# A change to a kernel

A Trainium2 kernel in Tile. Each change is traced through the code before it is run; then its result is given, and at the end why.

## The inputs

From the reference program:

~~~python
D_MODEL = 1024
BATCH = 1
SEQ = 1024
DEPTH = 1
CTX_LEN = 256
GRID_W = 64
CHUNK = 2 * GRID_W
ROWS_PER_CHUNK = CHUNK // GRID_W
D_SSM = D_MODEL // 2
SSM_GROUP = 16
N_SSM_GROUPS = D_SSM // SSM_GROUP
SSM_STATE = 64
D_SGU = D_MODEL // 2
N_SGU_GROUPS = 8
SGU_GROUP = D_SGU // N_SGU_GROUPS
D_IN = 2 * D_SSM + 3 * D_SGU + 2 * D_MODEL
DEEPNORM_ALPHA = (2.0 * DEPTH) ** 0.25
DEEPNORM_BETA = (8.0 * DEPTH) ** -0.25
LN_EPS = 1e-6
DT_MIN = 1e-3
DT_MAX = 1e-1
kernel_name = 'hybrid_s5_sgu_parallel_gated_prefix_dit'
~~~

## The kernel

This version passes the check below. Parts that the changes do not touch are left out, as marked.

~~~python
from contextlib import ExitStack
import concourse.bass as bass
import concourse.tile as tile
from concourse import mybir
from concourse._compat import with_exitstack
from concourse.masks import make_identity
F32 = mybir.dt.float32
F32R = mybir.dt.float32r
I32 = mybir.dt.int32
AF = mybir.ActivationFunctionType
OP = mybir.AluOpType
AX = mybir.AxisListType
D = 1024
# ... lines 14 to 19 stand in the diff
UB, ZB, ZA, GA, GB = 0, 4, 8, 12, 20
C_MOD, C_BLK, C_GLU, C_D, C_UA = 0, 16, 44, 48, 52
R_VB, R_LG, R_GATE, R_BO, R_OG, R_OB = 0, 512, 1536, 2560, 3584, 4608
@with_exitstack
def mixer_kernel(ctx: ExitStack, tc: tile.TileContext, a, out):
    nc = tc.nc
    V, S, Pl, PE = nc.vector, nc.scalar, nc.gpsimd, nc.tensor
# ... lines 27 to 111 stand in the diff
        S.activation(dh, src, AF.Identity, bias=mods[:, k, 0, n:n + 1], scale=mods[:, k, 1, n:n + 1])
        w = src.shape[-1]
        f = TMP("hf")
        V.tensor_scalar(f[:, :w], src, mods[:, k, 1, n:n + 1], mods[:, k, 0, n:n + 1], op0=OP.mult, op1=OP.add)
        Pl.tensor_tensor(dl, f[:, :w], dh.bitcast(F32), op=OP.subtract)
# ... lines 117 to 126 stand in the diff
        if hth[k] is None:
            hth[k] = G(f"hh{k}", dt=F32R)
            htl[k] = G(f"hl{k}", dt=F32R)
        p = BANK(f"pt{k}{hf}")
        for i in range(4):
# ... lines 132 to 180 stand in the diff
    cth = [G(f"ch{i}", (128, 4, 256), F32R) for i in range(2)]
    ctl = [G(f"cl{i}", (128, 4, 256), F32R) for i in range(2)]
    for k in range(8):
        p = BANK(f"pc{k}")
        for j in range(2):
            PE.transpose(p[:, j * 128:(j + 1) * 128], xc[j][:, k * 128:(k + 1) * 128], ident)
        modulate(cth[k // 4][:, k % 4, :], ctl[k // 4][:, k % 4, :], p[:, :256], k, 1)
# ... lines 188 to 228 stand in the diff
            ts(t2, t2, cst, None, OP.add, None)
        tt(o, t0, t0, OP.mult)
        tt(t2, t2, o, OP.mult)
        tt(t2, t2, t0, OP.add)
        ts(t2, t2, 1.0, None, OP.add, None)
        ts(t0, t1, 0.5, MAGIC, OP.mult, OP.add)
        ts(t0, t0, MAGIC, None, OP.subtract, None)
        tt(t1, t1, t0, OP.subtract)
        ts(i0, t0, 127.0, 8388608.0, OP.add, OP.mult)
        ts(i1, t1, 127.0, 8388608.0, OP.add, OP.mult)
        tt(t2, t2, i0.bitcast(F32), OP.mult)
        tt(o, t2, i1.bitcast(F32), OP.mult)
    dtt, mag, ang = r_[0], r_[1], r_[2]
    exp_(dtt, ldt, r_[3], r_[4], r_[5], dti[:, 0, :], dti[:, 1, :])
    tt(r_[6], lr, dtt, OP.mult)
    exp_(mag, r_[6], r_[3], r_[4], r_[5], dti[:, 2, :], dti[:, 3, :])
    tt(ang, li, dtt, OP.mult)
# ... lines 246 to 254 stand in the diff
    ts(sn, sn, -1.6666654611e-1, None, OP.add, None)
    tt(sn, sn, z, OP.mult)
    tt(sn, sn, w, OP.mult)
    tt(sn, sn, w, OP.add)
    ts(cs, z, 2.443315711809948e-5, -1.388731625493765e-3, OP.mult, OP.add)
    tt(cs, cs, z, OP.mult)
# ... lines 261 to 274 stand in the diff
    pw = G("pw", (128, 8, 2, 64))
    ar, ai = pw[:, 0, 0, :], pw[:, 0, 1, :]
    t0, t1 = r_[11], r_[12]
    tt(t0, cs, eve, OP.mult)
    tt(t1, sn, odd, OP.mult)
    tt(t0, t0, t1, OP.subtract)
    tt(ar, mag, t0, OP.mult)
    tt(t0, sn, eve, OP.mult)
    tt(t1, cs, odd, OP.mult)
    tt(t0, t0, t1, OP.add)
    tt(ai, mag, t0, OP.mult)
    den, nr, fr, fi = r_[0], r_[3], r_[13], r_[14]
    tt(t0, lr, lr, OP.mult)
    tt(t1, li, li, OP.mult)
    tt(den, t0, t1, OP.add)
    V.reciprocal(den, den)
    ts(nr, ar, 1.0, None, OP.subtract, None)
    tt(t0, nr, lr, OP.mult)
    tt(t1, ai, li, OP.mult)
    tt(t0, t0, t1, OP.add)
    tt(fr, t0, den, OP.mult)
    tt(t0, ai, lr, OP.mult)
# ... lines 297 to 364 stand in the diff
                p = BANK(f"pA{b}{d}{h}", (128, 4, 128))
# ... lines 366 to 432 stand in the diff
                for h in range(2):
# ... lines 434 to 515 stand in the diff
            for i in range(4):
                g = 4 * h + i
                PE.matmul(p[:, i, :], um[:, g, :], mt[:, g, :], start=True, stop=False)
                for d in range(2):
                    PE.matmul(p[:, i, :], zs[d][:, g, :], cas[d][:, g].rearrange("p i h -> p (i h)"),
                              start=False, stop=d == 1)
            S.activation(gtk[:, :, 64 * h:64 * h + 64].rearrange("p t (g h) -> p g t h", h=16),
                         p.rearrange("p g (t h) -> p g t h", h=16), AF.Gelu_apprx_tanh)
        g_ = G(f"gT{b}")
        for h in range(2):
            p = BANK(f"pg{b}{h}")
            for i in range(4):
                PE.transpose(p[:, 128 * i:128 * i + 128], gtk[:, 4 * h + i, :], ident)
# ... lines 529 to 632 stand in the diff
        V.scalar_tensor_tensor(xr, xr, ALPHA, gbo, op0=OP.mult, op1=OP.add)
        r = G(f"r{t}")
# ... lines 635 to 650 stand in the diff
        p = [BANK(f"po{t}{h}") for h in range(2)]
        for h in range(2):
            for k in range(8):
                out_mm(t, h, k, p[h])
        out_tile(t, p)
def _layout(i):
    import numpy as np
    f = {k: np.asarray(v) for k, v in i.items()}
    o = {}
    o["x"] = f["x"][0]
    o["cc"] = np.stack([f["c"][0], f["c_ctx"]], -1).reshape(8, 128, 2).transpose(1, 0, 2)
    o["ctx"] = f["ctx"][0]
    wm = f["w_mod"][0]
    o["wm"] = wm[:, :2048].reshape(8, 128, 2, 8, 128).transpose(3, 2, 1, 0, 4)
    o["w_gate"] = wm[:, 2048:].reshape(8, 128, 1024)
# ... lines 666 to 672 stand in the diff
    def colunits(w):
        return w.reshape(4, 128, -1, 256).transpose(2, 1, 0, 3)
    o["w_glu"] = colunits(f["glu_w"][0])
    o["w_a"] = colunits(f["w_branch_a"][0])
    o["w_b"] = colunits(f["w_branch_b"][0])
    o["w_out"] = f["w_out"][0].reshape(8, 128, 1024)
# ... lines 679 to 685 stand in the diff
    o["log_dt"] = f["ssm_log_dt"][0].reshape(64)
    for n in ("b_re", "b_im"):
        o[n] = f["ssm_" + n][0].reshape(64, 64, 16).transpose(1, 0, 2)
    for n in ("c_re", "c_im"):
        o[n] = f["ssm_" + n][0].reshape(64, 16, 64).transpose(2, 0, 1)
    o["wst"] = f["sgu_w"][0].transpose(2, 0, 1)
    o["sgu_b"] = f["sgu_b"][0].reshape(4, 2, 128).transpose(1, 0, 2).reshape(2, 512)
    return {k: np.ascontiguousarray(v) for k, v in o.items()}
def kernel(**inputs):
    import concourse.bacc as _bacc
    from concourse.bass_utils import run_bass_kernel_spmd as _run
    nc = _bacc.Bacc("TRN2", target_bir_lowering=False, num_devices=1)
    arrays = {"in_" + k: v for k, v in _layout(inputs).items()}
    args = {k[3:]: nc.dram_tensor(k, v.shape, F32, kind="ExternalInput").ap() for k, v in arrays.items()}
# ... lines 700 to 703 left out
    return r.results[0]["out_0"].reshape(1, 1024, 1024)
~~~

## The check

Each version is built for the chip and then run in the instruction-level simulator with its race detector on. The run must end, and the outputs must be finite and agree with the reference within bounds. A version can fail by a data race, a semaphore race, a deadlock, NaN or inf, wrong values, a read of memory that it has not written, or a refusal by the build. The simulator fills memory that was never written with NaN and refuses most reads of bytes that still belong to an earlier tile. Tile gives a tile its slot at its first write; tiles of one tag take their slots in the order in which the code first writes them, while other ready work may be reordered; a deadlock over slots is found when the kernel is built.

## Change 1, to the kernel above

~~~diff
--- before.py
+++ after.py
@@ -14,6 +14,7 @@
 T = 8
 NC_ = 128
 NX = 32
+NSLOT = 161
 ALPHA = 2.0 ** 0.25
 EPS = 1e-6
 MAGIC = 12582912.0
@@ -27,85 +28,105 @@
     sb = ctx.enter_context(tc.tile_pool(name="sb", bufs=1))
     psum = ctx.enter_context(tc.tile_pool(name="psum", bufs=8, space=bass.MemoryType.PSUM))
     dram = ctx.enter_context(tc.tile_pool(name="dram", bufs=1, space=bass.MemoryType.DRAM))
-    NG = 31
-    def G(name, shape=(128, 1024), dt=F32):
-        return sb.tile(list(shape), dt, name=name, tag="g", bufs=NG)
-    def BIG(name, shape, dt=F32):
-        return sb.tile(list(shape), dt, name=name, tag="v20", bufs=2)
-    def RAW(name, shape=(128, 1024)):
-        return sb.tile(list(shape), F32, name=name, tag="raw", bufs=2)
-    def W4(name, shape, dt=F32R):
-        return sb.tile(list(shape), dt, name=name, tag="wsp", bufs=4)
-    def TMP(name, shape=(128, 512), dt=F32):
-        return sb.tile(list(shape), dt, name=name, tag="tmp", bufs=5)
-    def ST(name, shape):
-        return sb.tile(list(shape), F32, name=name, tag="st", bufs=8)
+    def pool_of(tag, bufs, dshape, ddt=F32):
+        def make(name, shape=dshape, dt=ddt):
+            return sb.tile(list(shape), dt, name=name, tag=tag, bufs=bufs)
+        return make
+    G = pool_of("g", 27, (128, 1024))
+    BIG = pool_of("big", 1, (128, 2 * NSLOT * 32))
+    RAW = pool_of("raw", 3, (128, 1024))
+    WSP = pool_of("wsp", 6, (128, 1024), F32R)
+    TMP = pool_of("tmp", 4, (128, 512))
+    ROW = pool_of("row", 2, (128, 1280))
+    ST = pool_of("st", 12, (128, 12))
     def C(name, shape, dt=F32):
         return sb.tile(list(shape), dt, name=name)
     def BANK(name, shape=(128, 512)):
         return psum.tile(list(shape), F32, name=name, tag="b", bufs=8)
     def dma(o, i):
         nc.sync.dma_start(o, i)
-    def row_bcast(off, n, nparts=128):
-        r = a["rows"]
+    def row_bcast(name, off, n, nparts=128):
+        r = a[name]
         return bass.AP(tensor=r.tensor, offset=r.offset + off, ap=[[0, nparts], [1, n]])
-    nsplit = [0]
-    def split(hi, lo, src):
+    def split(hi, lo, src, eng=None):
         S.activation(hi, src, AF.Copy)
-        nsplit[0] += 1
-        V.tensor_tensor(lo, src, hi.bitcast(F32), op=OP.subtract)
-    def wload(name, ap, shape, scale=None):
-        raw = RAW(name + "r", shape)
-        dma(raw, ap)
-        if scale is not None:
-            V.tensor_tensor(raw, raw, scale, op=OP.mult)
-        hi = W4(name + "h", shape)
-        lo = W4(name + "l", shape)
-        split(hi, lo, raw)
-        return hi, lo
+        (eng or Pl).tensor_tensor(lo, src, hi.bitcast(F32), op=OP.subtract)
     def mm3(o, wh, wl, rh, rl, first, last):
         PE.matmul(o, wh, rh, start=first, stop=False)
-        PE.matmul(o, wh, rl, start=False, stop=False)
-        PE.matmul(o, wl, rh, start=False, stop=last)
+        PE.matmul(o, wl, rh, start=False, stop=False)
+        PE.matmul(o, wh, rl, start=False, stop=last)
+    jobs, loaded, emitted = [], {}, [0]
+    def job(key, ap, shape, eng=None):
+        jobs.append((key, ap, shape, eng))
+    def emit_load():
+        key, ap, shape, eng = jobs[emitted[0]]
+        emitted[0] += 1
+        raw = RAW("r_" + key, shape)
+        dma(raw, ap)
+        hi, lo = WSP("h_" + key, shape), WSP("l_" + key, shape)
+        split(hi, lo, raw, eng)
+        loaded[key] = (hi, lo)
+    def weights(key, ahead=2):
+        i = [j[0] for j in jobs].index(key)
+        while emitted[0] < min(i + 1 + ahead, len(jobs)):
+            emit_load()
+        return loaded[key]
+    for q in range(4):
+        job(f"vb{q}", a["w_vb"][q], (128, 2, 512))
+    for i in range(8):
+        job(f"blk{i}", a["w_blk"][i], (128, 8, 128))
+    for i in range(ZA, ZA + 4):
+        job(f"blk{i}", a["w_blk"][i], (128, 8, 128))
+    for j in range(2):
+        job(f"glu{j}", a["w_glu"][j], (128, 4, 256))
+    for g0, w in ((GA, "w_a"), (GB, "w_b")):
+        for i in range(8):
+            job(f"blk{g0 + i}", a["w_blk"][g0 + i], (128, 8, 128))
+            if i % 2 == 0:
+                job(f"{w}{i // 2}", a[w][i // 2], (128, 4, 256))
     cc = C("cc", [128, 8, 2])
     dma(cc, a["cc"])
+    wmt = {}
+    def load_wm(k):
+        for s in range(2):
+            w = WSP(f"wm{k}{s}", (128, 8, 128), F32)
+            dma(w, a["wm"][k, s])
+            wmt[k, s] = w
+    xv = a["x"].rearrange("(t p) d -> t p d", p=128)
+    xn = {}
+    def load_x(t):
+        xn[t] = G(f"x{t}")
+        dma(xn[t], xv[t])
+    load_wm(0)
     cols = C("cols", [128, 56])
     dma(cols, a["cols"])
+    for t in range(4):
+        load_x(t)
+    load_wm(1)
     ident = C("ident", [128, 128])
     make_identity(nc, ident)
-    sgn = C("sgn", [128, 1])
-    Pl.memset(sgn[0:64], 1.0)
-    Pl.memset(sgn[64:128], -1.0)
     half = C("half", [128, 1])
     Pl.memset(half, -0.5)
+    ones = C("ones", [128, 128])
+    Pl.memset(ones, 1.0)
     sc = C("sc", [128, 8, 2])
     S.activation(sc, cc, AF.Silu)
     V.tensor_scalar(cols[:, 8:16], cols[:, 8:16], 1.0, None, op0=OP.add)
     mods = C("mods", [128, 8, 2, 2])
     def moments(src, name):
-        w = src.shape[-1]
-        n = w // 512
-        st = ST(name + "s", [128, n, 6])
+        n = src.shape[-1] // 512
+        st = ST(name + "s")[:, :6 * n].rearrange("p (n s) -> p n s", n=n)
         for i in range(n):
             V.bn_stats(st[:, i, :], src[:, i * 512:(i + 1) * 512])
-        mv = ST(name + "m", [128, 2])
-        V.bn_aggr(mv, st)
-        rs = ST(name + "r", [128, 1])
-        V.tensor_scalar(rs, mv[:, 1:2], EPS, None, op0=OP.add)
-        Pl.tensor_tensor(rs, rs, half, op=OP.pow)
-        return mv, rs
+        mv = ST(name + "m")
+        V.bn_aggr(mv[:, 0:2], st)
+        V.tensor_scalar(mv[:, 2:3], mv[:, 1:2], EPS, None, op0=OP.add)
+        Pl.tensor_tensor(mv[:, 3:4], mv[:, 2:3], half, op=OP.pow)
+        return mv, mv[:, 0:1], mv[:, 3:4]
     def norm_rows(x, name):
-        mv, rs = moments(x, name)
-        nm = ST(name + "n", [128, 1])
-        V.scalar_tensor_tensor(nm, mv[:, 0:1], -1.0, rs, op0=OP.mult, op1=OP.mult)
-        S.activation(x, x, AF.Identity, bias=nm, scale=rs)
-    xv = a["x"].rearrange("(t p) d -> t p d", p=128)
-    xn = []
-    def load_x(t):
-        x = G(f"x{t}")
-        dma(x, xv[t])
-        norm_rows(x, f"lx{t}")
-        xn.append(x)
+        mv, mu, rs = moments(x, name)
+        V.scalar_tensor_tensor(mv[:, 4:5], mu, -1.0, rs, op0=OP.mult, op1=OP.mult)
+        S.activation(x, x, AF.Identity, bias=mv[:, 4:5], scale=rs)
     hth = [None] * 8
     htl = [None] * 8
     def modulate(dh, dl, src, k, n):
@@ -117,10 +138,8 @@
     def mod(k):
         pm = BANK(f"pm{k}")
         for s in range(2):
-            w = RAW(f"wm{k}{s}", (128, 8, 128))
-            dma(w, a["wm"][k, s])
             for q in range(8):
-                PE.matmul(pm[:, 2 * s:2 * s + 2], w[:, q, :], sc[:, q, :], start=q == 0, stop=q == 7)
+                PE.matmul(pm[:, 2 * s:2 * s + 2], wmt[k, s][:, q, :], sc[:, q, :], start=q == 0, stop=q == 7)
         V.tensor_tensor(mods[:, k], pm[:, 0:4].rearrange("p (s n) -> p s n", s=2),
                         cols[:, k:k + 9:8].unsqueeze(2).to_broadcast([128, 2, 2]), op=OP.add)
     def trans_h(k, hf):
@@ -132,49 +151,70 @@
             PE.transpose(p[:, i * 128:(i + 1) * 128], xn[4 * hf + i][:, k * 128:(k + 1) * 128], ident)
         sl = slice(hf * 512, hf * 512 + 512)
         modulate(hth[k][:, sl], htl[k][:, sl], p, k, 0)
-    uwh = BIG("uwh", [128, 4, 2, 512], F32R)
-    uwl = BIG("uwl", [128, 4, 2, 512], F32R)
+    uw = BIG("uw", (128, 2, 4, 2, 512), F32R)
     def load_uw(q):
         raw = RAW(f"uw{q}", (128, 2, 512))
         dma(raw, a["w_ua"][q])
-        split(uwh[:, q], uwl[:, q], raw)
+        split(uw[:, 0, q], uw[:, 1, q], raw)
+    def uwk(k, b):
+        bs = slice(128 * b, 128 * b + 128)
+        return uw[:, 0, k // 2, k % 2, bs], uw[:, 1, k // 2, k % 2, bs]
     acc = {}
     def ua_step(k, hf):
         sl = slice(hf * 512, hf * 512 + 512)
         for b in range(4):
             if k == 0:
                 acc[b] = BANK(f"pu{b}{hf}")
-            bs = slice(128 * b, 128 * b + 128)
-            mm3(acc[b], uwh[:, k // 2, k % 2, bs], uwl[:, k // 2, k % 2, bs], hth[k][:, sl], htl[k][:, sl],
-                k == 0, k == 7)
-    ud = dram.tile([4, 128, T, 160], F32, name="ud")
+            mm3(acc[b], *uwk(k, b), hth[k][:, sl], htl[k][:, sl], k == 0, k == 7)
+    ud = dram.tile([4, T, 128, 160], F32, name="ud")
     ut = []
     def ua_out(hf):
         for b in range(4):
             if hf == 0:
-                ut.append(G(f"ut{b}", (128, T, 128)))
+                ut.append(WSP(f"ut{b}", (128, T, 128), F32))
             S.activation(ut[b][:, :, 64 * hf:64 * hf + 64], acc[b].rearrange("p (c t) -> p t c", t=T),
                          AF.Identity, bias=cols[:, C_UA + b:C_UA + b + 1])
             if hf == 1:
-                dma(ud[b, :, :, 32:160], ut[b])
-    for t in range(4):
-        load_x(t)
+                dma(ud[b].rearrange("t p c -> p t c")[:, :, 32:160], ut[b])
+    lam = C("lam", [128, 2, 64])
+    ldt = C("ldt", [128, 64])
+    for t in range(2):
+        norm_rows(xn[t], f"lx{t}")
+    load_uw(0)
+    for t in range(2, 4):
+        norm_rows(xn[t], f"lx{t}")
+    mod(0)
+    trans_h(0, 0)
+    load_wm(2)
+    mod(1)
     for k in range(8):
-        mod(k)
-        if k % 2 == 0:
-            load_uw(k // 2)
-        trans_h(k, 0)
+        if k % 2 == 0 and k < 6:
+            load_uw(k // 2 + 1)
+        if k + 3 < 8:
+            load_wm(k + 3)
+        if k >= 3 and k < 7:
+            load_x(k + 1)
+            norm_rows(xn[k + 1], f"lx{k + 1}")
+        if k + 1 < 8:
+            trans_h(k + 1, 0)
+        if k + 2 < 8:
+            mod(k + 2)
         ua_step(k, 0)
-        if k >= 4:
-            load_x(k)
+        if k == 1:
+            for h in range(2):
+                dma(lam[64 * h:64 * h + 64], a["lam"])
+            dma(ldt, row_bcast("log_dt", 0, 64))
     ua_out(0)
+    trans_h(0, 1)
+    trans_h(1, 1)
     for k in range(8):
-        trans_h(k, 1)
+        if k + 2 < 8:
+            trans_h(k + 2, 1)
         ua_step(k, 1)
     ua_out(1)
     xc = []
     for j in range(2):
-        t = G(f"xc{j}")
+        t = RAW(f"xc{j}")
         dma(t, a["ctx"][128 * j:128 * j + 128])
         norm_rows(t, f"lc{j}")
         xc.append(t)
@@ -188,41 +228,28 @@
     uct = G("uct", (128, 4, T, 32))
     for b in range(4):
         p = BANK(f"pcu{b}")
-        bs = slice(128 * b, 128 * b + 128)
         for k in range(8):
-            mm3(p[:, :256], uwh[:, k // 2, k % 2, bs], uwl[:, k // 2, k % 2, bs],
-                cth[k // 4][:, k % 4, :], ctl[k // 4][:, k % 4, :], k == 0, k == 7)
+            mm3(p[:, :256], *uwk(k, b), cth[k // 4][:, k % 4, :], ctl[k // 4][:, k % 4, :], k == 0, k == 7)
         S.activation(uct[:, b], p[:, :256].rearrange("p (c t) -> p t c", t=T), AF.Identity,
                      bias=cols[:, C_UA + b:C_UA + b + 1])
-        dma(ud[b, :, :, 0:32], uct[:, b])
-    lam = C("lam", [128, 2, 64])
-    for h in range(2):
-        dma(lam[64 * h:64 * h + 64], a["lam"])
-    ldt = C("ldt", [128, 64])
-    dma(ldt, bass.AP(tensor=a["log_dt"].tensor, offset=a["log_dt"].offset, ap=[[0, 128], [1, 64]]))
-    xb, xbs, xcr, xci = (G(n, (128, 64, 16)) for n in ("xb", "xbs", "xcr", "xci"))
-    for top, bot, r, i in ((xb, xbs, "b_re", "b_im"), (xcr, xci, "c_re", "c_im")):
-        dma(top[0:64], a[r])
-        dma(top[64:128], a[i])
-        dma(bot[0:64], a[i])
-        dma(bot[64:128], a[r])
-    Pl.tensor_scalar(xcr[64:128], xcr[64:128], -1.0, None, op0=OP.mult)
+        dma(ud[b].rearrange("t p c -> p t c")[:, :, 0:32], uct[:, b])
     dt_ = G("disc", (128, 16, 64))
-    dti = G("disci", (128, 16, 64), I32)
-    E = V
+    dti = TMP("disci", (128, 4, 64), I32)
     def ts(o, i, s1, s2, o0, o1):
-        E.tensor_scalar(o, i, s1, s2, op0=o0, op1=o1) if o1 is not None else \
-            E.tensor_scalar(o, i, s1, None, op0=o0)
+        V.tensor_scalar(o, i, s1, s2, op0=o0, op1=o1) if o1 is not None else \
+            V.tensor_scalar(o, i, s1, None, op0=o0)
     def tt(o, x, y, op):
-        E.tensor_tensor(o, x, y, op=op)
+        V.tensor_tensor(o, x, y, op=op)
+    def stt(o, x, s, y):
+        V.scalar_tensor_tensor(o, x, s, y, op0=OP.mult, op1=OP.add)
     lr, li = lam[:, 0, :], lam[:, 1, :]
     r_ = [dt_[:, i, :] for i in range(16)]
     def exp_(o, x, t0, t1, t2, i0, i1):
         ts(t0, x, -150.0, 130.0, OP.max, OP.min)
         ts(t1, t0, 1.4426950408889634, MAGIC, OP.mult, OP.add)
         ts(t1, t1, MAGIC, None, OP.subtract, None)
-        V.scalar_tensor_tensor(t0, t1, -0.693359375, t0, op0=OP.mult, op1=OP.add)
-        V.scalar_tensor_tensor(t0, t1, 2.12194440e-4, t0, op0=OP.mult, op1=OP.add)
+        stt(t0, t1, -0.693359375, t0)
+        stt(t0, t1, 2.12194440e-4, t0)
         ts(t2, t0, 1.9875691500e-4, 1.3981999507e-3, OP.mult, OP.add)
         for cst in (8.3334519073e-3, 4.1665795894e-2, 1.6666665459e-1, 5.0000001201e-1):
             tt(t2, t2, t0, OP.mult)
@@ -246,9 +273,9 @@
     q, w, z, sn, cs, odd, eve, sg = (r_[i] for i in range(3, 11))
     ts(q, ang, 0.6366197723675814, MAGIC, OP.mult, OP.add)
     ts(q, q, MAGIC, None, OP.subtract, None)
-    V.scalar_tensor_tensor(w, q, -1.5703125, ang, op0=OP.mult, op1=OP.add)
-    V.scalar_tensor_tensor(w, q, -4.837512969970703125e-4, w, op0=OP.mult, op1=OP.add)
-    V.scalar_tensor_tensor(w, q, -7.54978995489188216e-8, w, op0=OP.mult, op1=OP.add)
+    stt(w, q, -1.5703125, ang)
+    stt(w, q, -4.837512969970703125e-4, w)
+    stt(w, q, -7.54978995489188216e-8, w)
     tt(z, w, w, OP.mult)
     ts(sn, z, -1.9515295891e-4, 8.3321608736e-3, OP.mult, OP.add)
     tt(sn, sn, z, OP.mult)
@@ -261,14 +288,14 @@
     ts(cs, cs, 4.166664568298827e-2, None, OP.add, None)
     tt(cs, cs, z, OP.mult)
     tt(cs, cs, z, OP.mult)
-    V.scalar_tensor_tensor(cs, z, -0.5, cs, op0=OP.mult, op1=OP.add)
+    stt(cs, z, -0.5, cs)
     ts(cs, cs, 1.0, None, OP.add, None)
     ts(odd, q, 0.25, 0.375, OP.mult, OP.subtract)
     ts(odd, odd, MAGIC, None, OP.add, None)
     ts(odd, odd, MAGIC, None, OP.subtract, None)
-    V.scalar_tensor_tensor(q, odd, -4.0, q, op0=OP.mult, op1=OP.add)
+    stt(q, odd, -4.0, q)
     ts(sg, q, 2.0, None, OP.is_ge, None)
-    V.scalar_tensor_tensor(odd, sg, -2.0, q, op0=OP.mult, op1=OP.add)
+    stt(odd, sg, -2.0, q)
     ts(eve, odd, -1.0, 1.0, OP.mult, OP.add)
     ts(sg, sg, -2.0, 1.0, OP.mult, OP.add)
     tt(mag, mag, sg, OP.mult)
@@ -297,68 +324,65 @@
     tt(t1, nr, li, OP.mult)
     tt(t0, t0, t1, OP.subtract)
     tt(fi, t0, den, OP.mult)
-    scr1 = G("scr1", (128, 8, 2, 64))
-    scr2 = G("scr2", (128, 8, 2, 64))
-    def cmul(dst, n, x, yr, yi):
-        u, v = scr1[:, :n], scr2[:, :n]
-        tt(u, x, yr.unsqueeze(1).unsqueeze(1).to_broadcast([128, n, 2, 64]), OP.mult)
-        tt(v, x, yi.unsqueeze(1).unsqueeze(1).to_broadcast([128, n, 2, 64]), OP.mult)
+    def cmul(dst, x, yr, yi):
+        n, w = x.shape[1], x.shape[3]
+        u = TMP("cmu", (128, 256 // w, 2, w))[:, :n]
+        v = TMP("cmv", (128, 256 // w, 2, w))[:, :n]
+        tt(u, x, yr.unsqueeze(1).unsqueeze(1).to_broadcast([128, n, 2, w]), OP.mult)
+        tt(v, x, yi.unsqueeze(1).unsqueeze(1).to_broadcast([128, n, 2, w]), OP.mult)
         tt(dst[:, :, 0, :], u[:, :, 0, :], v[:, :, 1, :], OP.subtract)
         tt(dst[:, :, 1, :], u[:, :, 1, :], v[:, :, 0, :], OP.add)
     n = 1
     while n < 8:
-        cmul(pw[:, n:2 * n], n, pw[:, 0:n], pw[:, n - 1, 0, :], pw[:, n - 1, 1, :])
+        cmul(pw[:, n:2 * n], pw[:, 0:n], pw[:, n - 1, 0, :], pw[:, n - 1, 1, :])
         n *= 2
-    fp = G("fp", (128, 8, 2, 64))
-    S.activation(fp[:, 0, 0, :], fr, AF.Copy)
-    S.activation(fp[:, 0, 1, :], fi, AF.Copy)
-    cmul(fp[:, 1:8], 7, pw[:, 0:7], fr, fi)
-    pb = G("pb", (128, 2, 8, 64))
-    nsg = C("nsg", [128, 1])
-    Pl.tensor_scalar(nsg, sgn, -1.0, None, op0=OP.mult)
-    for s in range(8):
-        for d in range(2):
-            k = 7 - s if d == 0 else s
-            gs = slice(32 * d, 32 * d + 32)
-            S.activation(pb[:, 0, s, gs], fp[:, k, 0, gs], AF.Copy)
-            S.activation(pb[:, 1, s, gs], fp[:, k, 1, gs], AF.Copy, scale=nsg)
-    pc = G("pc", (128, 2, 8, 64))
-    for i in range(8):
-        for d in range(2):
-            k = i if d == 0 else 7 - i
-            gs = slice(32 * d, 32 * d + 32)
-            S.activation(pc[:, 0, i, gs], pw[:, k, 0, gs], AF.Copy)
-            S.activation(pc[:, 1, i, gs], pw[:, k, 1, gs], AF.Copy, scale=-1.0)
+    pwf = G("pwf", (128, 8, 2, 64))
+    for j in range(8):
+        S.activation(pwf[:, j], pw[:, 7 - j], AF.Copy)
+    pb = G("pb", (128, 8, 2, 64))
+    S.activation(pb[:, 7, 0, 0:32], fr[:, 0:32], AF.Copy)
+    S.activation(pb[:, 7, 1, 0:32], fi[:, 0:32], AF.Copy)
+    S.activation(pb[:, 0, 0, 32:64], fr[:, 32:64], AF.Copy)
+    S.activation(pb[:, 0, 1, 32:64], fi[:, 32:64], AF.Copy)
+    cmul(pb[:, 0:7, :, 0:32], pwf[:, 1:8, :, 0:32], fr[:, 0:32], fi[:, 0:32])
+    cmul(pb[:, 1:8, :, 32:64], pw[:, 0:7, :, 32:64], fr[:, 32:64], fi[:, 32:64])
     acat = C("acat", [128, 2, 4, 16])
-    for d in range(2):
-        for h in range(2):
-            ps_ = slice(64 * h, 64 * h + 64)
-            gs = slice(32 * d + h, 32 * d + 32, 2)
-            S.activation(acat[ps_, d, 0, :], pw[ps_, 7, 0, gs], AF.Copy)
-            S.activation(acat[ps_, d, 1, :], pw[ps_, 7, 1, gs], AF.Copy, scale=-1.0)
-            S.activation(acat[ps_, d, 2, :], pw[ps_, 7, 1, gs], AF.Copy)
-            S.activation(acat[ps_, d, 3, :], pw[ps_, 7, 0, gs], AF.Copy)
-    def outer(dst, eng, pr, xr, xi, b, d):
+    for h in range(2):
+        ps_ = slice(64 * h, 64 * h + 64)
+        def a8(i):
+            return pw[ps_, 7, i, :].rearrange("p (d q h) -> p h d q", d=2, h=2)[:, h]
+        S.activation(acat[ps_, :, 0, :], a8(0), AF.Copy)
+        S.activation(acat[ps_, :, 1, :], a8(1), AF.Copy, scale=-1.0)
+        S.activation(acat[ps_, :, 2, :], a8(1), AF.Copy)
+        S.activation(acat[ps_, :, 3, :], a8(0), AF.Copy)
+    def outer(dst, tmp, eng, pr, xr, xi, b, d, last):
         gs = slice(32 * d + 8 * b, 32 * d + 8 * b + 8)
-        tmp = G("otmp", (128, 8, 8, 16))
         sh = [128, 8, 8, 16]
         def bc(i, x):
-            return (pr[:, i, :, gs].rearrange("p k g -> p g k").unsqueeze(3).to_broadcast(sh),
+            return (pr[:, :, i, gs].rearrange("p k g -> p g k").unsqueeze(3).to_broadcast(sh),
                     x[:, gs, :].unsqueeze(2).to_broadcast(sh))
         p0, x0 = bc(0, xr)
         p1, x1 = bc(1, xi)
         eng.tensor_tensor(dst, p0, x0, op=OP.mult)
         eng.tensor_tensor(tmp, p1, x1, op=OP.mult)
-        eng.tensor_tensor(dst, dst, tmp, op=OP.add)
-    vst = [BIG(f"vst{d}", [128, 160, 2, 16]) for d in range(2)]
+        eng.tensor_tensor(dst, dst, tmp, op=last)
+    def load_pair(n, top, bot):
+        x, y = G("x" + n, (128, 64, 16)), G("y" + n, (128, 64, 16))
+        dma(x[0:64], a[top])
+        dma(x[64:128], a[bot])
+        dma(y[0:64], a[bot])
+        dma(y[64:128], a[top])
+        return x, y
+    xb, xbs = load_pair("b", "b_re", "b_im")
+    Pl.tensor_scalar(xbs[0:64], xbs[0:64], -1.0, None, op0=OP.mult)
+    vst = BIG("vst", (128, 2, NSLOT, 2, 16))
     bbar = G("bbar", (128, 64, 16))
     for b in range(4):
-        u160 = sb.tile([128, 8, 160], F32, name=f"u160_{b}", tag="u160", bufs=1)
-        for t in range(T):
-            dma(u160[16 * t:16 * t + 16], ud[b, :, t, :].rearrange("(g h) c -> h g c", h=16))
+        u160 = ROW(f"u160_{b}", (128, 8, 160))
+        dma(u160, ud[b].rearrange("t (h g) c -> (t h) g c", g=8))
         for d in range(2):
             ab = G(f"ab{b}{d}", (128, 8, 8, 16))
-            outer(ab, V, pb, xb, xbs, b, d)
+            outer(ab, G("abtmp", (128, 8, 8, 16)), V, pb, xb, xbs, b, d, OP.add)
             S.activation(bbar[:, 32 * d + 8 * b:32 * d + 8 * b + 8, :], ab[:, :, 7 if d == 0 else 0, :], AF.Copy)
             abt = G(f"abt{b}{d}", (128, 8, 128))
             for h in range(2):
@@ -366,67 +390,80 @@
                 for g in range(4):
                     PE.transpose(p[:, g, :], ab[:, 4 * h + g].rearrange("p k h -> p (k h)"), ident)
                 S.activation(abt[:, 4 * h:4 * h + 4, :], p, AF.Copy)
-            for par in range(2):
-                for qq in range(2):
-                    p = BANK(f"pv{b}{d}{par}{qq}", (128, 2, 256))
-                    for i in range(2):
-                        g = 2 * (2 * qq + i) + par
-                        PE.matmul(p[:, i, 0:160], abt[:, g, :], u160[:, g, :], start=True, stop=True)
-                    q0 = 4 * b + 2 * qq
-                    for cp in range(2):
-                        src = p[64 * cp:64 * cp + 64]
-                        dst = vst[d][64 * par:64 * par + 64, :, cp, q0:q0 + 2]
-                        if d == 0:
-                            S.activation(dst.rearrange("p c q -> p q c"), src[:, :, 0:160], AF.Copy)
-                        else:
-                            S.activation(dst[:, 0:128].rearrange("p c q -> p q c"), src[:, :, 32:160], AF.Copy)
-                            S.activation(dst[:, 128:160].rearrange("p c q -> p q c"), src[:, :, 0:32], AF.Copy)
-    def scan(eng, d, lbl):
-        order = list(range(160)) if d == 0 else list(range(159, -1, -1))
-        m = C(f"scm{d}", [128, 2, 2, 16])
-        s1 = C(f"scs{d}", [128, 2, 16])
-        ac = acat[:, d].rearrange("p (o c) q -> p o c q", o=2)
-        v = vst[d]
-        for prev, cur in zip(order[:-1], order[1:]):
-            if (cur == 0) if d == 1 else (cur == 159):
-                break
-            eng.tensor_tensor(m, ac, v[:, prev].unsqueeze(1).to_broadcast([128, 2, 2, 16]), op=OP.mult)
-            eng.tensor_tensor(s1, m[:, :, 0, :], m[:, :, 1, :], op=OP.add)
-            eng.tensor_tensor(v[:, cur], v[:, cur], s1, op=OP.add)
-    brow = TMP("brow")
-    dma(brow, row_bcast(R_VB, 512))
-    lnr = G("lnr")
-    dma(lnr, row_bcast(R_LG, 1024))
-    wst = G("wst", (128, 8, 128))
-    dma(wst, a["wst"])
-    sgb = TMP("sgb", (128, 4, 128))
+            for q in range(4):
+                p = BANK(f"pv{b}{d}{q}", (128, 2, 256))
+                for c in range(2):
+                    for par in range(2):
+                        PE.matmul(p[64 * par:64 * par + 64, c, 0:160], abt[:, 2 * q + par, 64 * c:64 * c + 64],
+                                  u160[:, 2 * q + par, :], start=True, stop=True)
+                S.activation(vst[:, d, 0:160, :, 4 * b + q].rearrange("p s c -> p c s"), p[:, :, 0:160], AF.Copy)
+    v0 = vst[:, 0, 0]
+    def slots(f, b, mid=None):
+        dims = [[(NSLOT + b - f) * 32, 2]] + ([[0, mid]] if mid else []) + [[1, 32]]
+        return bass.AP(tensor=v0.tensor, offset=v0.offset + f * 32, ap=[list(v0.ap[0])] + dims)
+    scm = C("scm", [128, 2, 2, 2, 16])
+    scs = C("scs", [128, 2, 32])
+    ac = acat.rearrange("p d (o c) q -> p d o (c q)", o=2)
+    mo = scm.rearrange("p d o c q -> p d o (c q)")
+    mi = scm.rearrange("p d o c q -> p (d o) c q")
+    so = scs.rearrange("p d (o q) -> p (d o) q", o=2)
+    prev = (0, 31)
+    for n in range(1, 159):
+        cur = (n, 31 - n if n < 32 else 191 - n)
+        dst = (n, 160) if n == 31 else cur
+        V.tensor_tensor(mo, ac, slots(*prev, mid=2), op=OP.mult)
+        V.tensor_tensor(so, mi[:, :, 0, :], mi[:, :, 1, :], op=OP.add)
+        V.tensor_tensor(slots(*dst), slots(*cur), scs, op=OP.add)
+        prev = dst
+    row0 = ROW("row0")
+    dma(row0[:, 0:512], row_bcast("rows", R_VB, 512))
     for h in range(2):
-        dma(sgb[64 * h:64 * h + 64],
-            bass.AP(tensor=a["sgu_b"].tensor, offset=a["sgu_b"].offset + 512 * h, ap=[[0, 64], [1, 512]]))
+        dma(row0[64 * h:64 * h + 64, 512:1024], row_bcast("sgu_b", 512 * h, 512, 64))
+    sgb = row0[:, 512:1024].rearrange("p (c n) -> p c n", c=4)
+    lnr = ROW("lnr")
+    dma(lnr[:, 0:1024], row_bcast("rows", R_LG, 1024))
     pvb = [BANK(f"pvb{k}") for k in range(8)]
     for q in range(4):
-        wh, wl = wload(f"wv{q}", a["w_vb"][q], (128, 2, 512))
+        wh, wl = weights(f"vb{q}")
         for kk in range(8):
+            ks = slice(128 * kk, 128 * kk + 128)
             for j in range(2):
                 k = 2 * q + j
-                ks = slice(128 * kk, 128 * kk + 128)
-                mm3(pvb[kk], hth[k][:, ks], htl[k][:, ks], wh[:, j, :], wl[:, j, :], k == 0, k == 7)
+                PE.matmul(pvb[kk], hth[k][:, ks], wh[:, j, :], start=k == 0, stop=False)
+                PE.matmul(pvb[kk], hth[k][:, ks], wl[:, j, :], start=False, stop=False)
+                PE.matmul(pvb[kk], htl[k][:, ks], wh[:, j, :], start=False, stop=k == 7)
     vt = []
     for kk in range(8):
         if kk % 2 == 0:
             vpair = G(f"vt{kk}", (128, 2, 512))
         v = vpair[:, kk % 2, :]
-        V.tensor_tensor(v, pvb[kk], brow, op=OP.add)
+        V.tensor_tensor(v, pvb[kk], row0[:, 0:512], op=OP.add)
         S.activation(v, v, AF.Gelu_apprx_tanh)
-        mv, rs = moments(v, f"lv{kk}")
-        V.scalar_tensor_tensor(v, v, mv[:, 0:1], lnr[:, 0:512], op0=OP.subtract, op1=OP.mult)
+        mv, mu, rs = moments(v, f"lv{kk}")
+        V.scalar_tensor_tensor(v, v, mu, lnr[:, 0:512], op0=OP.subtract, op1=OP.mult)
         V.scalar_tensor_tensor(v, v, rs, lnr[:, 512:1024], op0=OP.mult, op1=OP.add)
         vt.append(v)
-    scan(V, 0, "f")
-    scan(Pl, 1, "b")
-    vm = []
+    def proj(blk, evac):
+        wh, wl = weights(f"blk{blk}", min(2, 7 - blk) if blk < ZA else 2)
+        for hf in range(2):
+            p = BANK(f"pp{blk}{hf}")
+            sl = slice(512 * hf, 512 * hf + 512)
+            for k in range(8):
+                mm3(p, wh[:, k, :], wl[:, k, :], hth[k][:, sl], htl[k][:, sl], k == 0, k == 7)
+            evac(p, sl)
+    def act_into(blk, fn, dst=None, then=None):
+        def evac(p, sl):
+            t = dst[:, sl] if dst is not None else TMP("act")
+            S.activation(t, p, fn, bias=cols[:, C_BLK + blk:C_BLK + blk + 1])
+            if then is not None:
+                then(t, sl)
+        proj(blk, evac)
+    vm = [G(f"vm{i}") for i in range(4)]
+    for i in range(4):
+        act_into(UB + i, AF.Gelu_apprx_tanh, dst=vm[i])
+    wst = RAW("wst", (128, 8, 128))
+    dma(wst, a["wst"])
     for cb in range(4):
-        m = G(f"vm{cb}")
         for hf in range(2):
             p = BANK(f"ps{cb}{hf}", (128, 4, 128))
             for i in range(4):
@@ -434,82 +471,74 @@
                     g = 2 * cb + h
                     PE.matmul(p[64 * h:64 * h + 64, i, :], vt[4 * hf + i][:, 64 * g:64 * g + 64], wst[:, g, :],
                               start=True, stop=True)
-            V.tensor_tensor(m[:, 512 * hf:512 * hf + 512].rearrange("p (k n) -> p k n", k=4), p,
-                            sgb[:, cb, :].unsqueeze(1).to_broadcast([128, 4, 128]), op=OP.add)
-        vm.append(m)
-    def proj(blk, evac):
-        wh, wl = wload(f"wb{blk}", a["w_blk"][blk], (128, 8, 128))
-        for hf in range(2):
-            p = BANK(f"pp{blk}{hf}")
+            t = TMP("svb", (128, 4, 128))
+            V.tensor_tensor(t, p, sgb[:, cb, :].unsqueeze(1).to_broadcast([128, 4, 128]), op=OP.add)
             sl = slice(512 * hf, 512 * hf + 512)
-            for k in range(8):
-                mm3(p, wh[:, k, :], wl[:, k, :], hth[k][:, sl], htl[k][:, sl], k == 0, k == 7)
-            evac(p, sl)
-    def act_of(blk, fn, then):
-        def evac(p, sl):
-            t = TMP("act")
-            S.activation(t, p, fn, bias=cols[:, C_BLK + blk:C_BLK + blk + 1])
-            then(t, sl)
-        proj(blk, evac)
-    def into(dst, eng):
-        def f(t, sl):
-            eng.tensor_tensor(dst[:, sl], dst[:, sl], t, op=OP.mult)
-        return f
-    for i in range(4):
-        act_of(UB + i, AF.Gelu_apprx_tanh, into(vm[i], V))
-    ybd = dram.tile([4, 128, 1024], F32, name="ybd")
-    for i in range(4):
-        act_of(ZB + i, AF.Silu, into(vm[i], V))
-        dma(ybd[i], vm[i])
+            V.tensor_tensor(vm[cb][:, sl], vm[cb][:, sl], t.rearrange("p k n -> p (k n)"), op=OP.mult)
+    xcr, xci = load_pair("c", "c_re", "c_im")
+    Pl.tensor_scalar(xcr[64:128], xcr[64:128], -1.0, None, op0=OP.mult)
     mask = C("mask", [128, 16])
     V.tensor_reduce(mask, ident.rearrange("p (j h) -> p h j", h=16), axis=AX.X, op=OP.add)
     wd = dram.tile([32, 16, 240], F32, name="wd")
-    gt = []
-    for b in range(4):
-        cas = []
+    ctab = (pw, pwf)
+    def kernels(b):
         pk = BANK(f"pk{b}", (128, 2, 256))
         for d in range(2):
-            ca = G(f"ca{b}{d}", (128, 8, 8, 16))
-            outer(ca, V, pc, xcr, xci, b, d)
-            cas.append(ca)
+            ca = G(f"kca{b}{d}", (128, 8, 8, 16))
+            outer(ca, G("katmp", (128, 8, 8, 16)), Pl, ctab[d], xcr, xci, b, d, OP.subtract)
+            gg = 32 * d + 8 * b
             for k in range(4):
                 for par in range(2):
+                    lh = bbar[:, gg + 2 * k:gg + 2 * k + 2, :].rearrange("p g h -> p (g h)")
+                    o = pk[32 * k:32 * k + 32, par, :]
                     g = 2 * k + par
-                    gg = 32 * d + 8 * b
-                    lh = bbar[:, gg + 2 * k:gg + 2 * k + 2, :].rearrange("p g h -> p (g h)")
-                    o = p0 = pk[32 * k:32 * k + 32, par, :]
-                    i0 = 0 if d == 0 else 1
-                    PE.matmul(o[:, 128 * d:128 * d + 112], lh, ca[:, g, i0:i0 + 7, :].rearrange("p i h -> p (i h)"),
+                    PE.matmul(o[:, 128 * d:128 * d + 112], lh, ca[:, g, d:d + 7, :].rearrange("p i h -> p (i h)"),
                               start=True, stop=True)
                     PE.matmul(o[:, 128 * d + 112:128 * d + 128], lh, xcr[:, gg + g, :], start=True, stop=True)
         wk = TMP(f"wk{b}", (128, 2, 240))
         S.activation(wk[:, :, 0:112], pk[:, :, 128:240], AF.Copy)
         S.activation(wk[:, :, 128:240], pk[:, :, 0:112], AF.Copy)
-        dm = ST("dm", [128, 16])
-        V.tensor_scalar(dm, mask, cols[:, C_D + b:C_D + b + 1], None, op0=OP.mult)
-        dk = ST("dk", [128, 2, 16])
-        V.tensor_tensor(dk, pk[:, :, 112:128], dm.unsqueeze(1).to_broadcast([128, 2, 16]), op=OP.add)
-        V.tensor_tensor(wk[:, :, 112:128], pk[:, :, 240:256], dk, op=OP.add)
-        for k in range(4):
-            for par in range(2):
-                dma(wd[8 * b + 2 * k + par], wk[32 * k + 16 * par:32 * k + 16 * par + 16, par, :])
-        mt = G(f"mt{b}", (128, 8, 128))
+        dm = TMP(f"dm{b}", (128, 3, 16))
+        V.tensor_scalar(dm[:, 2, :], mask, cols[:, C_D + b:C_D + b + 1], None, op0=OP.mult)
+        V.tensor_tensor(dm[:, 0:2, :], pk[:, :, 112:128], dm[:, 2, :].unsqueeze(1).to_broadcast([128, 2, 16]), op=OP.add)
+        V.tensor_tensor(wk[:, :, 112:128], pk[:, :, 240:256], dm[:, 0:2, :], op=OP.add)
+        for g in range(8):
+            dma(wd[8 * b + g], wk[16 * g:16 * g + 16, g % 2, :])
+    ybd = dram.tile([4, 128, 1024], F32, name="ybd")
+    def gate_yb(i):
+        def then(t, sl):
+            V.tensor_tensor(vm[i][:, sl], vm[i][:, sl], t, op=OP.mult)
+        act_into(ZB + i, AF.Silu, then=then)
+        dma(ybd[i], vm[i])
+    for i in range(4):
+        kernels(i)
+        gate_yb(i)
+    ytab = {}
+    def y_tables(b):
+        cas, zs = [], []
+        for d in range(2):
+            ca = WSP(f"ca{b}{d}", (128, 8, 8, 16), F32)
+            outer(ca, G("catmp", (128, 8, 8, 16)), V, ctab[d], xcr, xci, b, d, OP.subtract)
+            cas.append(ca)
+        mt = RAW(f"mt{b}", (128, 8, 128))
         for s in range(8):
             dma(mt[16 * s:16 * s + 16],
                 wd[8 * b:8 * b + 8, :, 16 * (7 - s):16 * (7 - s) + 128].rearrange("g h w -> h g w"))
-        um = G(f"um{b}", (128, 8, 128))
-        for t in range(T):
-            dma(um[16 * t:16 * t + 16], ud[b, :, t, 32:160].rearrange("(g h) c -> h g c", h=16))
-        zs = []
+        um = RAW(f"um{b}", (128, 8, 128))
+        dma(um, ud[b].rearrange("t (h g) c -> (t h) g c", g=8)[:, :, 32:160])
         for d in range(2):
-            zt = G(f"z{b}{d}", (128, 8, 128))
-            o = 31 if d == 0 else 1
+            zt = WSP(f"z{b}{d}", (128, 8, 128), F32)
+            o = 31 if d == 0 else 33
             for cp in range(2):
                 for par in range(2):
                     S.activation(zt[64 * cp:64 * cp + 64, par:8:2, :],
-                                 vst[d][64 * par:64 * par + 64, o:o + 128, cp, 4 * b:4 * b + 4].rearrange("p c q -> p q c"),
+                                 vst[64 * par:64 * par + 64, d, o:o + 128, cp, 4 * b:4 * b + 4].rearrange("p c q -> p q c"),
                                  AF.Copy)
             zs.append(zt)
+        ytab[b] = (cas, mt, um, zs)
+    gt = []
+    def y_block(b):
+        cas, mt, um, zs = ytab[b]
         gtk = G(f"gk{b}", (128, T, 128))
         for h in range(2):
             p = BANK(f"py{b}{h}", (128, 4, 128))
@@ -529,104 +558,110 @@
             V.tensor_copy(g_.rearrange("p (c t) -> p t c", t=T)[:, 4 * h:4 * h + 4, :],
                           p.rearrange("p (t c) -> p t c", t=4))
         gt.append(g_)
-    def split4(name, srcs):
-        h = BIG(name + "h", [128, 4, 1024], F32R)
-        l = BIG(name + "l", [128, 4, 1024], F32R)
-        for i in range(4):
-            split(h[:, i], l[:, i], srcs[i])
-        return h, l
+    y_tables(0)
+    for b in range(4):
+        if b < 3:
+            y_tables(b + 1)
+        y_block(b)
+    def gate_za(i):
+        def then(t, sl):
+            V.tensor_tensor(gt[i][:, sl], gt[i][:, sl], t, op=OP.mult)
+        act_into(ZA + i, AF.Silu, then=then)
+    gs = BIG("gs", (128, 2, 4, 1024), F32R)
     for i in range(4):
-        pass
-    gh, gl = split4("gs", gt)
+        split(gs[:, 0, i], gs[:, 1, i], gt[i], V)
+        gate_za(i)
+    for j in range(4):
+        wh, wl = weights(f"glu{j // 2}")
+        cs_ = slice(128 * (j % 2), 128 * (j % 2) + 128)
+        for hf in range(2):
+            p = BANK(f"pgl{j}{hf}")
+            sl = slice(512 * hf, 512 * hf + 512)
+            for k in range(4):
+                mm3(p, wh[:, k, cs_], wl[:, k, cs_], gs[:, 0, k, sl], gs[:, 1, k, sl], k == 0, k == 3)
+            t = TMP("act")
+            S.activation(t, p, AF.Sigmoid, bias=cols[:, C_GLU + j:C_GLU + j + 1])
+            V.tensor_tensor(gt[j][:, sl], gt[j][:, sl], t, op=OP.mult)
+    def branch(i, g0, w, y, then):
+        banks = []
+        def evac(p, sl):
+            t = TMP("act")
+            S.activation(t, p, AF.Sigmoid, bias=cols[:, C_BLK + g0 + i:C_BLK + g0 + i + 1])
+            banks.append((t, sl))
+        proj(g0 + i, evac)
+        wh, wl = weights(f"{w}{i // 2}")
+        cs_ = slice(128 * (i % 2), 128 * (i % 2) + 128)
+        for t, sl in banks:
+            p = BANK(f"pb{g0 + i}")
+            for k in range(4):
+                mm3(p, wh[:, k, cs_], wl[:, k, cs_], y[:, 0, k, sl], y[:, 1, k, sl], k == 0, k == 3)
+            then(t, p, sl)
+    m = []
+    weights(f"blk{GA}")
+    ys = BIG("yas", (128, 2, 4, 1024), F32R)
     for i in range(4):
-        act_of(ZA + i, AF.Silu, into(gt[i], V))
-    for jp in range(2):
-        wh, wl = wload(f"wg{jp}", a["w_glu"][jp], (128, 4, 256))
-        for ji in range(2):
-            j = 2 * jp + ji
-            for hf in range(2):
-                p = BANK(f"pgl{j}{hf}")
-                sl = slice(512 * hf, 512 * hf + 512)
-                cs_ = slice(128 * ji, 128 * ji + 128)
-                for k in range(4):
-                    mm3(p, wh[:, k, cs_], wl[:, k, cs_], gh[:, k, sl], gl[:, k, sl], k == 0, k == 3)
-                t = TMP("act")
-                S.activation(t, p, AF.Sigmoid, bias=cols[:, C_GLU + j:C_GLU + j + 1])
-                V.tensor_tensor(gt[j][:, sl], gt[j][:, sl], t, op=OP.mult)
-    ybs = []
+        split(ys[:, 0, i], ys[:, 1, i], gt[i], V)
+    gacc = G("gacc")
+    for i in range(8):
+        m.append(G(f"m{i}"))
+        def then_a(t, p, sl):
+            V.tensor_tensor(m[i][:, sl], t, p, op=OP.mult)
+        branch(i, GA, "w_a", ys, then_a)
+        r = RAW(f"wgt{i}")
+        dma(r, a["w_gate"][i])
+        if i == 0:
+            V.tensor_scalar(gacc, r, sc[:, 0, 0:1], None, op0=OP.mult)
+        else:
+            V.scalar_tensor_tensor(gacc, r, sc[:, i, 0:1], gacc, op0=OP.mult, op1=OP.add)
+    ys = BIG("ybs", (128, 2, 4, 1024), F32R)
     for i in range(4):
         t = RAW(f"yb{i}")
         dma(t, ybd[i])
-        ybs.append(t)
+        split(ys[:, 0, i], ys[:, 1, i], t, V)
+    gate = G("gate")
+    dma(gate, row_bcast("rows", R_GATE, 1024))
+    for i in range(8):
+        def then_b(t, p, sl):
+            V.tensor_tensor(t, t, p, op=OP.mult)
+            V.tensor_tensor(m[i][:, sl], m[i][:, sl], t, op=OP.add)
+        branch(i, GB, "w_b", ys, then_b)
         if i == 0:
-            yh = BIG("ybh", [128, 4, 1024], F32R)
-            yl = BIG("ybl", [128, 4, 1024], F32R)
-        split(yh[:, i], yl[:, i], t)
-    def branch(i, sg_blk, wbr, bh, bl, then):
-        wp = {}
-        if i % 2 == 0:
-            branch.w = wload(f"wbr{sg_blk}", wbr[i // 2], (128, 4, 256))
-        wh, wl = branch.w
-        cs_ = slice(128 * (i % 2), 128 * (i % 2) + 128)
-        def f(t, sl):
-            p = BANK(f"pb{sg_blk}")
-            for k in range(4):
-                mm3(p, wh[:, k, cs_], wl[:, k, cs_], bh[:, k, sl], bl[:, k, sl], k == 0, k == 3)
-            then(t, p, sl)
-        act_of(sg_blk, AF.Sigmoid, f)
-    t2 = []
-    for i in range(8):
-        t2.append(G(f"t2{i}"))
-        def then(t, p, sl):
-            V.tensor_tensor(t2[i][:, sl], t, p, op=OP.mult)
-        branch(i, GB + i, a["w_b"], yh, yl, then)
-    yah, yal = split4("ya", gt)
-    gacc = G("gacc")
-    for q in range(8):
-        r = RAW(f"wgt{q}")
-        dma(r, a["w_gate"][q])
-        if q == 0:
-            V.tensor_scalar(gacc, r, sc[:, 0, 0:1], None, op0=OP.mult)
-        else:
-            V.scalar_tensor_tensor(gacc, r, sc[:, q, 0:1], gacc, op0=OP.mult, op1=OP.add)
-    ones = C("ones", [128, 128])
-    Pl.memset(ones, 1.0)
-    gate = G("gate")
-    dma(gate, row_bcast(R_GATE, 1024))
-    for h in range(2):
-        p = BANK(f"pga{h}")
-        sl = slice(512 * h, 512 * h + 512)
-        PE.matmul(p, ones, gacc[:, sl], start=True, stop=True)
-        V.tensor_tensor(gate[:, sl], gate[:, sl], p, op=OP.add)
-    mh, ml = [], []
-    for i in range(8):
-        def then(t, p, sl):
-            V.tensor_tensor(t, t, p, op=OP.mult)
-            V.tensor_tensor(t2[i][:, sl], t2[i][:, sl], t, op=OP.add)
-        branch(i, GA + i, a["w_a"], yah, yal, then)
-        mh.append(G(f"mh{i}", dt=F32R))
-        ml.append(G(f"ml{i}", dt=F32R))
-        split(mh[i], ml[i], t2[i])
-    gbo = G("gbo")
-    dma(gbo, row_bcast(R_BO, 1024))
+            for h in range(2):
+                p = BANK(f"pga{h}")
+                sl = slice(512 * h, 512 * h + 512)
+                PE.matmul(p, ones, gacc[:, sl], start=True, stop=True)
+                V.tensor_tensor(gate[:, sl], gate[:, sl], p, op=OP.add)
+    gbo = ROW("gbo")[:, 0:1024]
+    dma(gbo, row_bcast("rows", R_BO, 1024))
     V.tensor_tensor(gbo, gbo, gate, op=OP.mult)
-    og, ob = G("og"), G("ob")
-    dma(og, row_bcast(R_OG, 1024))
-    dma(ob, row_bcast(R_OB, 1024))
+    wo, mhl = [], []
+    wobig = None
     ov = out.rearrange("(t p) d -> t p d", p=128)
-    woh, wol = [], []
-    wol5 = [BIG("wol0", [128, 5, 1024], F32R), BIG("wol1", [128, 3, 1024], F32R)]
     def load_wo(k):
+        nonlocal wobig
         r = RAW(f"wor{k}")
         dma(r, a["w_out"][k])
         V.tensor_tensor(r, r, gate, op=OP.mult)
-        woh.append(G(f"woh{k}", dt=F32R))
-        wol.append(wol5[k // 5][:, k % 5])
-        split(woh[k], wol[k], r)
+        if k < 3:
+            h, l = WSP(f"woh{k}"), WSP(f"wol{k}")
+        else:
+            if wobig is None:
+                wobig = BIG("wobig", (128, 10, 1024), F32R)
+            h, l = wobig[:, 2 * (k - 3)], wobig[:, 2 * (k - 3) + 1]
+        split(h, l, r, V)
+        wo.append((h, l))
+    def split_m(k):
+        h, l = G(f"mh{k}", dt=F32R), G(f"ml{k}", dt=F32R)
+        split(h, l, m[k], Pl)
+        mhl.append((h, l))
     def out_mm(t, h, k, p):
         ts_ = slice(128 * t, 128 * t + 128)
         sl = slice(512 * h, 512 * h + 512)
-        mm3(p, mh[k][:, ts_], ml[k][:, ts_], woh[k][:, sl], wol[k][:, sl], k == 0, k == 7)
+        mh, ml = mhl[k][0][:, ts_], mhl[k][1][:, ts_]
+        wh, wl = wo[k][0][:, sl], wo[k][1][:, sl]
+        PE.matmul(p, mh, wh, start=k == 0, stop=False)
+        PE.matmul(p, mh, wl, start=False, stop=False)
+        PE.matmul(p, ml, wh, start=False, stop=k == 7)
     def out_tile(t, p):
         xr = RAW(f"xr{t}")
         dma(xr, xv[t])
@@ -635,16 +670,23 @@
         for h in range(2):
             sl = slice(512 * h, 512 * h + 512)
             V.tensor_tensor(r[:, sl], p[h], xr[:, sl], op=OP.add)
-        mv, rs = moments(r, f"lo{t}")
-        V.scalar_tensor_tensor(r, r, mv[:, 0:1], og, op0=OP.subtract, op1=OP.mult)
+        mv, mu, rs = moments(r, f"lo{t}")
+        V.scalar_tensor_tensor(r, r, mu, og, op0=OP.subtract, op1=OP.mult)
         V.scalar_tensor_tensor(r, r, rs, ob, op0=OP.mult, op1=OP.add)
         dma(ov[t], r)
+    load_wo(0)
+    split_m(0)
     po = [[BANK(f"po{t}{h}") for h in range(2)] for t in range(4)]
     for k in range(8):
-        load_wo(k)
+        if k < 7:
+            load_wo(k + 1)
+            split_m(k + 1)
         for t in range(4):
             for h in range(2):
                 out_mm(t, h, k, po[t][h])
+    og, ob = G("og"), G("ob")
+    dma(og, row_bcast("rows", R_OG, 1024))
+    dma(ob, row_bcast("rows", R_OB, 1024))
     for t in range(4):
         out_tile(t, po[t])
     for t in range(4, 8):
@@ -666,7 +708,9 @@
     wi = f["w_in"][0]
     def units(w, rows, width):
         return w.reshape(-1, rows, 128, w.shape[1]).transpose(0, 2, 1, 3)
-    o["w_ua"] = units(wi[:, 0:512], 2, 512)
+    def hmajor(w):
+        return w.reshape(-1, 4, 8, 16).transpose(0, 1, 3, 2).reshape(-1, 512)
+    o["w_ua"] = units(hmajor(wi[:, 0:512]), 2, 512)
     o["w_vb"] = units(wi[:, 1536:2048], 2, 512)
     blk = np.concatenate([wi[:, 1024:1536], wi[:, 2048:2560], wi[:, 512:1024], wi[:, 2560:4608]], 1)
     o["w_blk"] = blk.reshape(8, 128, 28, 128).transpose(2, 1, 0, 3)
@@ -679,7 +723,7 @@
     bi = f["b_in"][0]
     bm = f["b_mod"][0]
     bblk = np.concatenate([bi[1024:1536], bi[2048:2560], bi[512:1024], bi[2560:4608]])
-    o["cols"] = np.concatenate([bm[:2048], bblk, f["glu_b"][0], f["ssm_d"][0], bi[:512]]).reshape(-1, 128).T
+    o["cols"] = np.concatenate([bm[:2048], bblk, f["glu_b"][0], f["ssm_d"][0], hmajor(bi[:512])[0]]).reshape(-1, 128).T
     o["rows"] = np.concatenate([bi[1536:2048], f["sgu_ln_g"][0], f["sgu_ln_b"][0], bm[2048:],
                                 f["b_out"][0], f["ln_g"][0], f["ln_b"][0]])
     o["lam"] = np.stack([f["ssm_lam_re"][0].reshape(64, 64).T, f["ssm_lam_im"][0].reshape(64, 64).T], 1)
~~~

### Trace

1. Hunks in order.
 - Constants: NSLOT = 161.
 - Pools: g 31→27, BIG one buffer (was two v20), RAW 3, WSP 6 (was 4), TMP 4, ROW 2, ST 12. `split` defaults to GpSimd. Weight loads become a prefetch queue `jobs`.
 - Front: `load_wm` into WSP, x loads and `mod`/`trans_h` moved ahead, one `uw`, `ud` re-laid as [4, T, 128, 160], `ut` in WSP.
 - Discretisation: `stt`, `cmul` on TMP, `pwf`, `pb`, `acat` rebuilt, signs moved into `xbs` and `OP.subtract`.
 - Scan: `vst` holds both directions, hand-built `slots`, one scan on VectorE.
 - SGU: `row0`, `lnr`, `vm` written first by UB.
 - `kernels(b)`, `y_tables`, `y_block` split and pipelined.
 - Tail: gs, yas, ybs, wobig in BIG; A branch before B; output weights in WSP and BIG.
 - Layout: `hmajor` on w_ua and its bias.

2. Space, bytes per partition. g 27·4096 = 110592; BIG 10304·4 = 41216; RAW 12288; WSP 24576; TMP 8192; ROW 2·5120 = 10240; ST 12·64 = 768 with 32-byte padding; constants (cc 64, cols 224, ident 512, half 32, ones 512, sc 64, mods 128, lam 512, ldt 256, acat 512, scm 512, scs 256, mask 64) = 3648. The sum is 211520. The Trainium skill's SBUF page gives about 208 KiB usable, 212992. The old version, added the same way (31 g, two 20480, raw 8192, wsp 16384, tmp 10240, st 1024, u160 5120, constants about 3712), comes to 212608, so the new total is smaller. The largest BIG users are vst (41216) and wobig (40960). It fits.

3. Front order. Does `trans_h(k+1, 0)` see `mods[:, k+1]`? mod(0) and mod(1) precede the loop, and trip k runs `mod(k + 2)`, so mod(k+1) came a trip earlier. WSP: wm0, wm1, wm2 fill six slots; trip 0 loads wm3 after mod(0) has read wm0; trip 4 loads wm7 after mod(4), run at trip 2. `load_uw(k // 2 + 1)` at k = 0, 2, 4 precedes its use at k = 2, 4, 6. x4..x7 load and normalise at k = 3..6, before the second half. G there holds at most 16 + 8 = 24.

4. `ud` layout. `hmajor` moves channel b·128 + g·16 + h to b·128 + h·8 + g, in weights and bias alike. `"t (h g) c -> (t h) g c"` with g=8 has t step 128·160 = 16·(8·160), so the merge is legal, and partition 16t + h matches `abt`'s (k h) rows and the later `um`. `ssm_d` stays g-major, matching pk partition 32k + 16g' + h. Values agree.

5. Signs and powers. Old pb gave −im on the top half and +im on the bottom; now `xbs[0:64]` is negated and the sum remains. Old pc negated im; now the product is subtracted. Is pb complete? Direction 0: slot 7 is f, slots 0..6 take pwf[s+1] = pw[6−s]. Direction 1: slot 0 is f, slots 1..7 take pw[s−1]. `ctab = (pw, pwf)` gives k = i and 7 − i. `cmul` temporaries are [4,2,64] for n ≤ 4 and [8,2,32] for n = 7, both 512 words. `acat` selects group 32d + 2q + h as before.

6. `pv` matmuls. Output is `p[64 * par:64 * par + 64, c, 0:160]`, M = 64 at column tile 0 or 64, one bank. Each is a complete group with start=True; the PSUM page says such a start clears bits, not data, so column block c = 0 survives c = 1. The copy reads only columns 0:160, all written.

7. Scan indices. Slot 160 is not written by the `0:160` copy; is it read first? n = 1: cur (1, 30), prev (0, 31). n = 31: cur (31, 0), dst (31, 160), which writes slot 160. n = 32: prev (31, 160), cur (32, 159). n = 158: cur (158, 33), the last needed in each direction. `z` reads 31:159 forward and 33:161 backward, so slot 160 is the state after the context. Unwritten forward slot 160 is never read.

8. Hand-built pattern. Step (161 + b − f)·32 from offset f·32 lands on direction 1, slot b: for (31, 160) it is 290·32 + 31·32 = 321·32, ending at 10304, the tile's size. Steps are positive (36·32 at the end). With mid the shape is [128, 2, 2, 32], equal to `ac` and `mo`; without it [128, 2, 32], equal to scs. The partition entry comes from `v0.ap[0]`, so dim 0 alone selects partitions, as the SBUF page demands. Whether dependencies follow a pattern built on `v0.tensor` rests on the builder; the tensor is the same handle.

9. G slots later. Sixteen h tiles stay until branch B ends. At the ab loop: 16 + pw, pwf, pb, xb, xbs, bbar = 22, plus ab, abtmp, abt = 25. At UB: 16 + pw, pwf, bbar + four vt + four vm = 27, exactly the limit. `load_pair("c")` then waits for vt, freed by SGU matmuls issued earlier. In `kernels`: 16 + 3 + 4 + 2 + kca + katmp = 27, and the next kca waits for finished uses. Tail: gT frees after the yas split, so 16 + gacc + 8 + gate = 26; mh/ml take the freed h tiles, then m 8 + gate + 16 = 25, and og, ob make 27. No tile waits on a later user of its own tag.

10. WSP in the y loop. y_tables(0) takes four and y_tables(1) needs four more of six. Does z10's wait close a cycle? z10 (ScalarE) waits for a slot of block 0, freed by y_block(0)'s PE matmuls. Those need cas0, mt0, um0, z00, z01 and two free banks, all supplied earlier, none from ScalarE after z10. RAW is alike: um1 waits for mt0 or um0, freed by the same matmuls, which need no later DMA. No cycle even with each queue in order.

11. WSP in the weight queue. After blk7 the ahead counts 2, 2, 1, 0 leave no pair prefetched into the y phase. In branch A, i = 1, `weights(blk GA+1)` emits w_a1 while w_a0, GA+1, GA+2 fill six slots: is that a deadlock? The new pair waits for GA+1, freed by proj(1)'s PE matmuls, which use loaded weights and free banks (earlier evacuations precede on ScalarE and VectorE). They never need w_a1. The pattern recurs at i = 3, 5, 7 and passes likewise.

12. BIG with one buffer: uw last read by context matmuls, vst last by y_tables(3), gs by glu, yas by branch A, ybs by branch B, then wobig at k = 3. Each first write follows those reads in code. `split(gs…, gt[i])` precedes `gate_za(i)`'s multiply, preserving GLU's ungated input.

13. Engines and banks. GpSimd's new work (`split`, `outer` in `kernels`, pow) reads SBUF only. The dk add takes one PSUM input. pvb takes all eight banks after the pv copies; po takes eight with no other bank until out_tile. ROW: row0 and lnr reuse u160 slots after their matmuls. `dm`, `wk` and `disci` fit TMP.

14. Weighing. No fault survives. The riskiest new access is the scan's `slots(*dst)` at slot 160, closed by `dst = (n, 160) if n == 31 else cur` and the read range 33:161. The tight points are 27 G slots at UB and the over-subscribed WSP, each cleared by PE work already issuable. The forecast is a pass, with residual doubt on dependency tracking of the hand-built pattern and the slot scheduler.

Verdict before the run: it passes the check (chance of passing: 82 in 100).

### Result

The version passed the check.

## Why change 1 passed

A near version deadlocked:

~~~text
DeadlockException: Deadlock detected!
Tile z00_3080 (needed by I-3081, InstActivation from kernel.py::535) is waiting for a slot of tag 'wsp' of pool 'sb' (bufs=6); all of that tag's slots are held by ca00_3059, ca01_3064, h_blk8_2883, h_blk9_2998, l_blk8_2884, l_blk9_2999.
Tile um1_3109 (needed by I-3110, InstDMACopy from kernel.py::47) is waiting for a slot of tag 'raw' of pool 'sb' (bufs=3); all of that tag's slots are held by mt0_3069, mt1_3100, um0_3078.
If the tiles on a line above must be live at the same time, raise bufs= for their tag or give some of them another tag.
  line 746, in kernel: with tile.TileContext(nc) as tc:
~~~

From that version to this one (the hunks that bear on the fault; one other is left out):

~~~diff
--- before.py
+++ after.py
@@ -445,5 +445,5 @@
         vt.append(v)
     def proj(blk, evac):
-        wh, wl = weights(f"blk{blk}")
+        wh, wl = weights(f"blk{blk}", min(2, 7 - blk) if blk < ZA else 2)
         for hf in range(2):
             p = BANK(f"pp{blk}{hf}")
~~~

The weakest place was the six-slot WSP tag in the y phase. `y_tables` takes `ca` and `z` for two directions, four slots per block, and nothing frees them before `y_block` has run its matmuls. Weight halves share the tag.

The line that protects this is `weights(f"blk{blk}", min(2, 7 - blk) if blk < ZA else 2)`. For blk 4 to 7 it lets loading run 2, 2, 1 and 0 jobs ahead, so loading stops at blk7 and blk7's pair is freed by its own projection.

The near version used the default `ahead=2`, so `weights("blk6")` loaded blk8 and `weights("blk7")` loaded blk9. Beyond `split` itself, their only readers are the projections in `gate_za`, after the y loop. Its message lists those two pairs and ca00, ca01 as the six holders while z00 waits. `y_block(0)`, which would free ca00 and ca01, needs z00: a cycle. The um1 line follows from it: mt0, um0 and mt1 wait for y blocks that cannot run.

Here ca0, z0 and ca1 fill six slots, and z10 waits only for `y_block(0)`, whose inputs are already supplied. The rule, that a slot frees only after all its tile's readers, comes from the message and the code. The one hunk left out above is not printed, so nothing is claimed for it.

On a chip. No chip run of this version is shown, and a pass in the simulator leaves that open.

The trace in hindsight. Step 11 decided it, with step 10: "leave no pair prefetched into the y phase" is exactly what the near version broke, and step 10's count of four plus four against six slots holds.

Step 13 is false in "GpSimd's new work (`split`, `outer` in `kernels`, pow)": pow stood there before, as `Pl.tensor_tensor(rs, rs, half, op=OP.pow)`. Its finding on SBUF operands stands.

The recounts agree: 211520 and 212608 bytes, 27 G slots at UB, scan slots 33:161, the pattern's end at 10304. Step 14 called slot 160 riskiest; the near run points to WSP.

Step 8 left dependency tracking of the hand-built pattern to the builder. The pass settles that doubt, and the slot-scheduling doubt, for this build and simulator only.

To carry over. When weight prefetch shares a slot tag with the tiles of a later phase, count two slots for each prefetched pair whose readers come after that phase, add the tiles of the phase that must be live at once, and compare the sum with `bufs`.
